# A change to a kernel

A Trainium2 kernel in Tile. Each change is traced through the code before it is run; then its result is given, and at the end why.

## The inputs

From the reference program:

~~~python
D_MODEL = 1024
BATCH = 1
SEQ = 1024
DEPTH = 1
GRID_W = 64
HEAD_DIM = 64
NA_HEADS = 8
NA_KH_MAX = 8
NA_KW = 16
NA_WIDTH = NA_HEADS * HEAD_DIM
SWA_Q_HEADS = 8
SWA_KV_HEADS = 2
SWA_WINDOW = 128
SWA_BLOCK = 128
SWA_Q_WIDTH = SWA_Q_HEADS * HEAD_DIM
SWA_KV_WIDTH = SWA_KV_HEADS * HEAD_DIM
ROPE_THETA = 500000.0
ROPE_DIM = HEAD_DIM // 4
D_FF = 4 * D_MODEL
IN_WIDTH = 3 * NA_WIDTH + SWA_Q_WIDTH + 2 * SWA_KV_WIDTH + 2 * D_MODEL
IN_SPLITS = [
    NA_WIDTH,
    2 * NA_WIDTH,
    3 * NA_WIDTH,
    3 * NA_WIDTH + SWA_Q_WIDTH,
    3 * NA_WIDTH + SWA_Q_WIDTH + SWA_KV_WIDTH,
    3 * NA_WIDTH + SWA_Q_WIDTH + 2 * SWA_KV_WIDTH,
    3 * NA_WIDTH + SWA_Q_WIDTH + 2 * SWA_KV_WIDTH + D_MODEL,
]
DEEPNORM_ALPHA = (2.0 * DEPTH) ** 0.25
DEEPNORM_BETA = (8.0 * DEPTH) ** -0.25
LN_EPS = 1e-5
MASK_VALUE = -1e30
kernel_name = "hybrid_natten_swa_gated_deepnorm_encoder"
_drawn_inputs = setup_inputs
def setup_inputs(seed: int = 0) -> dict:
    key = jax.random.key(seed)
    ks = jax.random.split(key, 24)
    f32 = jnp.float32
    beta = DEEPNORM_BETA
    def nrm(k, shape, scale):
        return jax.random.normal(k, shape, f32) * scale
    col_scale = jnp.concatenate([
        jnp.ones((2 * NA_WIDTH,), f32), jnp.full((NA_WIDTH,), beta, f32),
        jnp.ones((SWA_Q_WIDTH + SWA_KV_WIDTH,), f32), jnp.full((SWA_KV_WIDTH,), beta, f32),
        jnp.ones((2 * D_MODEL,), f32)])
    w_in = nrm(ks[1], (DEPTH, D_MODEL, IN_WIDTH), D_MODEL ** -0.5) * col_scale
    return {
        "x": jax.random.normal(ks[0], (BATCH, SEQ, D_MODEL), f32),
        "ln0_g": 1.0 + nrm(ks[2], (D_MODEL,), 0.05),
        "ln0_b": nrm(ks[3], (D_MODEL,), 0.02),
        "w_in": w_in,
        "b_in": nrm(ks[4], (DEPTH, IN_WIDTH), 0.02),
        "na_rpb": nrm(ks[5], (DEPTH, NA_HEADS, 2 * NA_KH_MAX - 1, 2 * NA_KW - 1), 0.1),
        "swa_sink": nrm(ks[6], (DEPTH, SWA_Q_HEADS), 0.5),
        "w_branch_na": nrm(ks[7], (DEPTH, NA_WIDTH, D_MODEL), NA_WIDTH ** -0.5 * beta),
        "w_branch_swa": nrm(ks[8], (DEPTH, SWA_Q_WIDTH, D_MODEL), SWA_Q_WIDTH ** -0.5 * beta),
        "w_out": nrm(ks[9], (DEPTH, D_MODEL, D_MODEL), D_MODEL ** -0.5 * beta),
        "b_out": nrm(ks[10], (DEPTH, D_MODEL), 0.02),
        "ln1_g": 1.0 + nrm(ks[11], (DEPTH, D_MODEL), 0.05),
        "ln1_b": nrm(ks[12], (DEPTH, D_MODEL), 0.02),
        "w_ff1": nrm(ks[13], (DEPTH, D_MODEL, D_FF), D_MODEL ** -0.5 * beta),
        "b_ff1": nrm(ks[14], (DEPTH, D_FF), 0.02),
        "w_ff2": nrm(ks[15], (DEPTH, D_FF, D_MODEL), D_FF ** -0.5 * beta),
        "b_ff2": nrm(ks[16], (DEPTH, D_MODEL), 0.02),
        "ln2_g": 1.0 + nrm(ks[17], (DEPTH, D_MODEL), 0.05),
        "ln2_b": nrm(ks[18], (DEPTH, D_MODEL), 0.02),
    }
def setup_inputs(seed=0):
    import zlib
    import numpy as np
    out = dict(_drawn_inputs(seed))
    spreads = {}
    factors = {'ln0_b': 2.981,
     'b_in': 8.0,
     'na_rpb': 8.0,
     'swa_sink': 8.0,
     'w_branch_na': 3.9,
     'w_branch_swa': 5.052,
     'w_out': 3.07,
     'b_out': 3.455,
     'ln1_b': 2.88,
     'b_ff1': 6.77,
     'b_ff2': 3.496,
     'ln2_b': 2.908}
    for name, (base, spread) in spreads.items():
        noise = np.random.default_rng([zlib.crc32(name.encode()), seed]).standard_normal(out[name].shape)
        drawn = base * np.exp(spread * noise) if base else spread * noise
        out[name] = __import__('jax').numpy.asarray(drawn.astype(out[name].dtype))
    for name, factor in factors.items():
        out[name] = (out[name] * factor).astype(out[name].dtype)
    return out
~~~

## The kernel

This version passes the check below. Parts that the changes do not touch are left out, as marked.

~~~python
import math
from contextlib import ExitStack
import numpy as np
import concourse.bass as bass
import concourse.tile as tile
from concourse import mybir
from concourse._compat import with_exitstack
F32 = mybir.dt.float32
F32R = mybir.dt.float32r
AF = mybir.ActivationFunctionType
ALU = mybir.AluOpType
P = 128
D = 1024
S = 1024
NK = D // P
GW = 64
ROWS = S // GW
NCG = 8
DFF = 4096
ALPHA = 2.0 ** 0.25
EPS = 1e-5
NEG = -1e30
C_QK = 0
C_V = 8
C_QB = 12
C_KB = 16
C_VB = 17
C_G = 18
C_F1 = 34
C_G1 = 66
C_B1 = 74
C_G0 = 82
C_B0 = 90
C_R = 98
C_S = 146
N_PAR = 154
B_V = 8
N_AHEAD = 4
D_W = 6, 12
D_NA = 4
# ... lines 41 to 57 stand in the diff
TC = {}
MANUAL = {mybir.EngineType.PE, mybir.EngineType.Activation, mybir.EngineType.DVE, mybir.EngineType.Pool,
          mybir.EngineType.SP}
NQ = 4
STEPS = ((1, "a"), (2, "b"), (6, "a"), (5, "c"), (7, "a"), (3, "c"), (4, "a"))
N_HEAD = 4
PSB = dict(mm=2, s=2, t=2, o=2)
SWAP = [(i + 8) % 16 if i < 16 else i for i in range(32)]
@with_exitstack
def encoder_block(ctx, tc, x, w_in, w_br, w_out, w_ff1, w_ff2, par, rows, rpbp,
                  ident_d, masks_d, rope_d, out):
    nc = tc.nc
    PE, ACT, DVE, POOL = nc.tensor, nc.scalar, nc.vector, nc.gpsimd
    def b32(ap):
        return ap.bitcast(F32)
    cp = ctx.enter_context(tc.tile_pool(name="const", bufs=1))
    r3p = ctx.enter_context(tc.tile_pool(name="r3p", bufs=1))
    r1x, wx = ExitStack(), ExitStack()
    r1p = r1x.enter_context(tc.tile_pool(name="r1p", bufs=1))
    wp = wx.enter_context(tc.tile_pool(name="wp", bufs=3))
    pp = ctx.enter_context(tc.tile_pool(name="pp", bufs=2, space=bass.MemoryType.PSUM))
    dp = ctx.enter_context(tc.tile_pool(name="dp", bufs=1, space=bass.MemoryType.DRAM))
    pstags = ("mm", "s", "t", "o")
    def psum(tag):
        return pp.tile([P, 512], F32, tag=tag, name=f"ps_{tag}", bufs=PSB[tag])
    mhalf = cp.tile([P, 1], F32, name="mhalf")
    POOL.memset(mhalf, -0.5)
    def row_bc(i):
        return rows[i].partition_broadcast(P)
    xn1_d = dp.tile([NCG, P, D], F32, name="xn1_d")
    rr_d = dp.tile([4, D], F32, name="rr_d")
    xr0_d = dp.tile([NCG, P, D], F32, name="xr0_d")
    xr_d = dp.tile([NCG, P, D], F32, name="xr_d")
    us_d = [dp.tile([7, P, 4, 512], F32, name=f"us_d{g}") for g in range(NQ)]
    sg_d = dp.tile([8, 2, 2, P, 512], F32, name="sg_d")
    e_d = dp.tile([8, 8, 31, 24], F32, name="e_d")
    xv = x.rearrange("(g t) d -> g t d", g=NCG)
    ov = out.rearrange("(g t) d -> g t d", g=NCG)
    def ln_stats(z, pool, tag):
        st = pool.tile([P, 2, 6], F32, tag=tag + "st", name="st", bufs=2)
        mv = pool.tile([P, 4], F32, tag=tag + "mv", name="mv", bufs=3)
        for i in range(2):
            DVE.bn_stats(out=st[:, i, :], in_=z[:, i * 512:(i + 1) * 512])
        DVE.bn_aggr(out=mv[:, 0:2], in_=st)
        DVE.tensor_scalar(out=mv[:, 2:3], in0=mv[:, 1:2], scalar1=EPS, scalar2=None, op0=ALU.add)
        POOL.tensor_tensor(out=mv[:, 3:4], in0=mv[:, 2:3], in1=mhalf, op=ALU.pow)
        return mv
    n_w = [0, 2]
    def w_pair(shape=(P, 8, P)):
        i = n_w[0] % n_w[1]
        n_w[0] += 1
        return [wp.tile(list(shape), F32R, tag=f"{t}{i}", name=t, bufs=1) for t in ("whi", "wlo")]
    W_ENG = dict(v=DVE, p=POOL)[W_ON]
    def dma_w(src):
        raw = wp.tile([P, 8, P], F32, tag="raw", name="raw", bufs=2)
        nc.sync.dma_start(raw, src)
        return raw
    hT = r1p.tile([P, 2, NK, S], F32R, tag="r1", name="hT")
    ln = r3p.tile([P, 8, D], F32, tag="r3", name="ln")
    x1p = ctx.enter_context(tc.tile_pool(name="x1p", bufs=1, side="right", reuse_waits="tile"))
    actx = ExitStack()
    ap = actx.enter_context(tc.tile_pool(name="ap", bufs=2, reuse_waits="tile"))
    def normalise(z, mv):
        POOL.tensor_scalar(out=mv[:, 2:3], in0=mv[:, 0:1], scalar1=mv[:, 3:4], scalar2=-1.0,
                           op0=ALU.mult, op1=ALU.mult)
        ACT.activation(z, z, AF.Identity, bias=mv[:, 2:3], scale=mv[:, 3:4])
    def ln0_load(half):
        for g in range(half * 4, half * 4 + 4):
            if g == 0:
                for n in range(2):
                    nc.sync.dma_start(ln[:, g, n * 512:(n + 1) * 512], xv[g][:, n * 512:(n + 1) * 512])
            else:
                nc.sync.dma_start(ln[:, g, :], xv[g])
    ln0_load(0)
    ident = cp.tile([P, P], F32, name="ident")
    nc.scalar.dma_start(ident, ident_d)
    prm = cp.tile([P, N_PAR], F32, name="prm")
    nc.sync.dma_start(prm, par)
    snk8 = cp.tile([P, 8], F32, name="snk8")
    def residual_rows():
        t = cp.tile([P, 4, 8], F32, name="rrow")
        for i, (x_, b_) in enumerate(((0, None), (1, 2), (3, None), (4, 5))):
            src = prm[:, C_R + 8 * x_:C_R + 8 * x_ + 8]
            POOL.tensor_scalar(out=t[:, i, :], in0=src, scalar1=ALPHA, scalar2=None, op0=ALU.mult)
            if b_ is not None:
                POOL.tensor_tensor(out=t[:, i, :], in0=t[:, i, :], in1=prm[:, C_R + 8 * b_:C_R + 8 * b_ + 8], op=ALU.add)
        nc.sync.dma_start(rr_d.rearrange("r (p j) -> p r j", j=8), t)
    r01 = x1p.tile([P, 2, D], F32, tag="m", name="r01")
    def residual0(n):
        m = n // 2
        if n % 2 == 0 and m < 4:
            z, ns = ln[:, m // 2, m % 2 * 512:(m % 2 + 1) * 512], slice(m % 2 * 512, (m % 2 + 1) * 512)
            for r, op in enumerate((ALU.mult, ALU.add)):
                DVE.tensor_tensor(out=z, in0=z, in1=r01[:, r, ns], op=op)
        elif n % 2 == 0 and m < 4 + NCG:
            nc.sync.dma_start(xr0_d[m - 4], ln[:, m - 4, :])
    ln_mv = {}
    def ln0_stats(g):
        mv = ln_mv[g] = ln_stats(ln[:, g, :], cp, "l0")
        POOL.tensor_scalar(out=mv[:, 2:3], in0=mv[:, 0:1], scalar1=mv[:, 3:4], scalar2=-1.0,
                           op0=ALU.mult, op1=ALU.mult)
    def ln0_norm(g, on_dve=False):
        z, mv = ln[:, g, :], ln_mv[g]
        if on_dve:
            DVE.tensor_scalar(out=z, in0=z, scalar1=mv[:, 0:1], scalar2=mv[:, 3:4], op0=ALU.subtract, op1=ALU.mult)
        else:
            ACT.activation(z, z, AF.Identity, bias=mv[:, 2:3], scale=mv[:, 3:4])
    zero = ap.tile([P, 512], F32R, tag="q", name="zero", bufs=3)
    DVE.memset(b32(zero), 0.0)
    idle_ps = psum("mm")
    def warm(n):
        for _ in range(n):
# ... lines 170 to 176 stand in the diff
        cs = slice(half * 512, (half + 1) * 512)
        ps = ln_ps[half, k]
        tag = ("vt", "pth", "x2", "ptl")[k % 4]
        t = ap.tile([P, 512], F32, tag=tag, name="t", bufs=2 if tag[0] == "p" else 1)
        ACT.activation(t, ps, AF.Identity, bias=prm[:, C_B0 + k:C_B0 + k + 1], scale=prm[:, C_G0 + k:C_G0 + k + 1])
        DVE.tensor_copy(hT[:, 0, k, cs], t)
        (POOL if k in LO_ON[half] else DVE).tensor_tensor(out=hT[:, 1, k, cs], in0=t, in1=b32(hT[:, 0, k, cs]),
                                               op=ALU.subtract)
    def h_perm(part, k, half):
        return hT[:, part, k, half * 512:(half + 1) * 512]
    def nat(t, half):
        return t.rearrange("p (r g c) -> p g r c", g=NCG, c=8)[:, half * 4:half * 4 + 4]
    def grp(t):
        return t.rearrange("p (g r c) -> p g r c", r=ROWS, c=8)
    def gemm3(ps, w, act, nk=NK, k0=0, first=True, last=True):
        hi, lo = w
        for k in range(nk):
            f, l = first and k == 0, last and k == nk - 1
            PE.matmul(ps, hi[:, k0 + k, :], act(0, k), start=f, stop=False)
            PE.matmul(ps, hi[:, k0 + k, :], act(1, k), start=False, stop=False)
            PE.matmul(ps, lo[:, k0 + k, :], act(0, k), start=False, stop=l)
    def gemm3_steps(ps, w, act):
        hi, lo = w[:2]
        for k in range(NK):
            for i, (a, b) in enumerate(((hi, 0), (hi, 1), (lo, 0))):
                yield
                PE.matmul(ps, a[:, k, :], act(b, k), start=(k == 0 and i == 0), stop=(k == NK - 1 and i == 2))
    later = []
    def defer(*fns, pe=False):
        later.append([fns[0], fns[1:], pe])
    def flush(pe=True):
        for e in list(later):
            if e[0] <= 0 and (pe or not e[2]):
                later.remove(e)
                e[1][0]()
                if e[1][1:]:
                    defer(*e[1][1:])
    def proj_v(w, bias, store):
        vv = ap.tile([P, 8, 2, 2, 64], F32R, tag="vv", name="vv")
        store.append(vv)
        for half in range(2):
            ps = psum("mm")
            yield from gemm3_steps(ps, w, lambda part, k: h_perm(part, k, half))
            vt = ap.tile([P, 512], F32, tag="vt", name="vt", bufs=1)
            ACT.activation(vt, ps, AF.Identity, bias=bias, scale=1.0)
            defer(D_V, lambda vt=vt, half=half: turn_v(vv, vt, half), pe=True)
    def proj_swa_v(w, bias, store):
        vv = ap.tile([P, 8, 2, 2, 64], F32R, tag="vv", name="vv")
        store.append(vv)
        vt = [ap.tile([P, 512], F32, tag=t, name="vt") for t in ("pth", "ptl")]
        for half in range(2):
            ps = psum("mm")
            yield from gemm3_steps(ps, w, lambda part, k: h_perm(part, k, half))
            for i in range(2):
                ACT.activation(vt[i].rearrange("p (r g c) -> p g r c", g=NCG, c=8)[:, half * 4:half * 4 + 4],
                               grp(ps)[:, :, i * 8:(i + 1) * 8], AF.Identity, bias=bias, scale=1.0)
        for i in range(2):
            defer(D_V + 4 * i, lambda i=i: turn_v(vv, vt[i], i), pe=True)
    def turn_v(vv, vt, half):
        pt = psum("t")
        for i in range(4):
            PE.transpose(pt[:, i * P:(i + 1) * P], vt[:, i * P:(i + 1) * P], ident)
        pv = pt.rearrange("p (g h f) -> p g h f", g=4, h=2)
        hh = vv[:, half * 4:half * 4 + 4, :, 0, :]
        ACT.copy(hh, pv)
        DVE.tensor_tensor(out=vv[:, half * 4:half * 4 + 4, :, 1, :], in0=pv, in1=b32(hh), op=ALU.subtract)
    def cols(c0):
        return w_in[B_V + (c0 - 1024) // P]
    def cols_na(h):
        return w_in[h]
    def proj_na_qk(h, w, store):
        q = ap.tile([P, S], F32R, tag="q", name="q", bufs=3)
        kh = ap.tile([P, S], F32R, tag="kh", name="kh")
        kl = ap.tile([P, S], F32R, tag="kl", name="kl")
        store.append((q, kh, kl))
        bq, bk = prm[0:64, C_QK + h:C_QK + h + 1], prm[64:P, C_QK + h:C_QK + h + 1]
        for half in range(2):
            cs = slice(half * 512, (half + 1) * 512)
            ps = psum("mm")
            yield from gemm3_steps(ps, w, lambda part, k: h_perm(part, k, half))
            def evac(cs=cs, ps=ps):
                ACT.activation(q[0:64, cs], ps[0:64, :], AF.Identity, bias=bq, scale=1.0)
                ACT.activation(kh[64:P, cs], ps[64:P, :], AF.Identity, bias=bk, scale=1.0)
                ACT.activation(kh[0:64, cs], ps[64:P, :], AF.Identity, bias=bk, scale=1.0)
            def evac2(cs=cs, ps=ps):
                DVE.scalar_tensor_tensor(out=q[64:P, cs], in0=ps[0:64, :], scalar=bq, in1=b32(q[0:64, cs]),
                                         op0=ALU.add, op1=ALU.subtract)
                DVE.scalar_tensor_tensor(out=kl[64:P, cs], in0=ps[64:P, :], scalar=bk, in1=b32(kh[64:P, cs]),
                                         op0=ALU.add, op1=ALU.subtract)
                DVE.tensor_copy(kl[0:64, cs], b32(kl[64:P, cs]))
            defer(0, evac, D_NA, evac2)
    mk = ap.tile([P, 640], F32, tag="mk", name="mk", bufs=1)
    bd = ap.tile([P, 384], F32, tag="x1", name="bd")
    rt = ap.tile([P, 2, S], F32, tag="vv", name="rt")
    def na_bias(h):
        tb = ap.tile([P, 16, 3, 8], F32, tag="x2", name="tb", bufs=1)
        for r in range(16):
            nc.sync.dma_start(tb[r * 8:(r + 1) * 8].rearrange("p a g c -> p a (g c)"),
                              e_d[h, :, 15 - r:31 - r, :])
        POOL.tensor_scalar(out=tb, in0=tb, scalar1=8.0, scalar2=None, op0=ALU.mult)
        bm = ap.tile([P, 896], F32, tag="x1", name="bm")
        for o, g0, n, m in ((0, 0, 3, mk[:, 0:384]), (384, 1, 2, mk[:, 384:640]), (640, 0, 2, mk[:, 384:640])):
            for g in range(n):
                POOL.tensor_tensor(
                    out=bm[:, o + g * P:o + (g + 1) * P].rearrange("p (a c) -> p a c", c=8),
                    in0=tb[:, :, g0 + g, :],
                    in1=m[:, g * P:(g + 1) * P].rearrange("p (a c) -> p a c", c=8), op=ALU.add)
        def bias_of(j):
            return bm[:, 384:640] if j == 0 else bm[:, 640:896] if j == 7 else bm[:, 0:384]
        return bias_of
    n_rope = [0]
    def rope(ps, bias, half, then, late=D_ROPE):
        cs = slice(half * 512, (half + 1) * 512)
        b = []
        def evac():
            tag = ("x2", "wlo2")[n_rope[0] % 2]
            n_rope[0] += 1
            b.append((ap if tag == "x2" else wp).tile([P, 512], F32, tag=tag, name="qf", bufs=1))
            ACT.activation(b[0], ps, AF.Identity, bias=bias, scale=1.0)
        def turn():
            qf = b[0]
            qs = ap.tile([P, 512], F32, tag="vt", name="qs", bufs=1)
            DVE.stream_shuffle(qs, qf, SWAP)
            POOL.tensor_tensor(out=qf, in0=qf, in1=rt[:, 0, cs], op=ALU.mult)
            POOL.tensor_tensor(out=qs, in0=qs, in1=rt[:, 1, cs], op=ALU.mult)
            POOL.tensor_tensor(out=qf, in0=qf, in1=qs, op=ALU.add)
        hi, lo = then
        defer(0, evac, late[0], turn, late[1], lambda: hi(b[0]), late[2], lambda: lo(b[0]))
    def proj_swa_k(w, store):
        khs = [ap.tile([P, S], F32R, tag="kh", name="kh") for _ in range(2)]
        kls = [ap.tile([P, S], F32R, tag="kl", name="kl") for _ in range(2)]
        store.append((khs, kls))
        for half in range(2):
            ps = psum("mm")
            yield from gemm3_steps(ps, w, lambda part, k: h_perm(part, k, half))
            def hi(kf, half=half):
                for i in range(2):
                    a, b = slice(i * 64, i * 64 + 64), slice(64 - i * 64, 128 - i * 64)
                    ACT.copy(nat(khs[i][a], half), grp(kf[a]))
                    ACT.copy(nat(khs[i][b], half), grp(kf[a]))
            def lo(kf, half=half):
                for i in range(2):
                    a, b = slice(i * 64, i * 64 + 64), slice(64 - i * 64, 128 - i * 64)
                    DVE.tensor_tensor(out=nat(kls[i][a], half), in0=grp(kf[a]), in1=nat(b32(khs[i][a]), half),
                                      op=ALU.subtract)
                    DVE.tensor_copy(nat(kls[i][b], half), nat(b32(kls[i][a]), half))
            rope(ps, prm[:, C_KB:C_KB + 1], half, (hi, lo))
    def proj_swa_q(hp, w, store):
        qs = [ap.tile([P, S], F32R, tag="q", name="q", bufs=3) for _ in range(2)]
        store.extend(qs)
        for half in range(2):
            ps = psum("mm")
            yield from gemm3_steps(ps, w, lambda part, k: h_perm(part, k, half))
            def hi(qf, half=half):
                for i in range(2):
                    a = slice(i * 64, i * 64 + 64)
                    ACT.copy(nat(qs[i][a], half), grp(qf[a]))
            def lo(qf, half=half):
                for i in range(2):
                    a, b = slice(i * 64, i * 64 + 64), slice(64 - i * 64, 128 - i * 64)
                    DVE.tensor_tensor(out=nat(qs[i][b], half), in0=grp(qf[a]), in1=nat(b32(qs[i][a]), half),
                                      op=ALU.subtract)
            rope(ps, prm[:, C_QB + hp:C_QB + hp + 1], half, (hi, lo), D_ROPE2 if hp else D_ROPE)
    def band(j):
        return bd[:, 128:384] if j == 0 else bd[:, 0:256] if j == 7 else bd
    def gate_w(gi, f):
# ... lines 343 to 352 stand in the diff
    def gate_ahead(i):
        def both(w):
            yield from gate_half(i, w, 0)
            yield from gate_half(i, w, 1)
        return gate_w(i % 2, 8 - N_AHEAD + i // 2), both
    def blocks(todo):
        todo = list(todo)
        got = {}
        def fetch(j):
            raw = dma_w(todo[j][0])
            def split_hi():
                if j not in got:
                    got[j] = w_pair()
                    ACT.copy(got[j][0], raw)
            def split_lo():
                if len(got[j]) == 2:
                    got[j].append(0)
                    W_ENG.tensor_tensor(out=got[j][1], in0=raw, in1=b32(got[j][0]), op=ALU.subtract)
            def both():
                split_hi()
                split_lo()
            defer(D_W[0], split_hi, D_W[1], split_lo)
            return both
        force = {0: fetch(0)}
        yield
        for j, (_, run) in enumerate(todo):
            force[j]()
            if j + 1 < len(todo):
                force[j + 1] = fetch(j + 1)
            yield from run(got[j])
    swa_kv, swa_v, swa_q, na_qk, na_v = [], [], [], [], []
    class Head:
        def __init__(self, n):
            self.n = n
            self.pairs = {}
        def get(self):
            n = self.n
            if n < 8:
                khs, kls = swa_kv[0]
                return (swa_q[n], khs[n // 4], kls[n // 4]), swa_v[0], n // 4, band, n, 4 + n // 2, (n % 2) * 64
            h = n - 8
            return na_qk[h], na_v[h // 2], h % 2, na_bias_of[h], None, h // 2, (h % 2) * 64
    na_bias_of = {}
    heads = [Head(n) for n in range(16)]
    def part_a(s):
        hd, t = heads[s // 4], s % 4
        (q, kh, kl), _, _, bias_of, sink_h, _, _ = hd.get()
        st = ap.tile([P, 8], F32, tag="st", name="st", bufs=4)
        pns = []
        for i in range(2):
            j = 2 * t + i
            c0, c1 = max(j - 1, 0), min(j + 2, 8)
            n = (c1 - c0) * P
            ps = psum("s")
            PE.matmul(ps[:, :n], q[:, j * P:(j + 1) * P], kh[:, c0 * P:c1 * P], start=True, stop=False)
            PE.matmul(ps[:, :n], q[:, j * P:(j + 1) * P], kl[:, c0 * P:c1 * P], start=False, stop=True)
            p = ap.tile([P, 384], F32, tag="ss", name="ss", bufs=6)
            DVE.tensor_tensor_reduce(out=p[:, :n], in0=ps[:, :n], in1=bias_of(j), scale=1.0, scalar=NEG,
                                     op0=ALU.add, op1=ALU.max, accum_out=st[:, i:i + 1])
            pns.append((p, n, c0))
        if sink_h is None:
            DVE.tensor_scalar(out=st[:, 2:4], in0=st[:, 0:2], scalar1=-0.125, scalar2=None, op0=ALU.mult)
        else:
            DVE.tensor_scalar(out=st[:, 2:4], in0=st[:, 0:2], scalar1=snk8[:, sink_h:sink_h + 1],
                              scalar2=-0.125, op0=ALU.max, op1=ALU.mult)
        hd.pairs[t] = pns, st
    def part_e(s):
        if s >= 64:
# ... lines 421 to 442 left out
    def part_b(s, between):
# ... lines 444 to 446 left out
        for c in range(max(2 * t - 1, 0), min(2 * t + 3, 8)):
            for i in range(2):
                if abs(2 * t + i - c) <= 1:
                    order.append((c, i))
# ... lines 451 to 454 left out
        for a, b in ((0, cut), (cut, len(order))):
            pt = psum("t")
            for u in range(a, b):
                c, i = order[u]
                p, n, c0 = pns[i]
                PE.transpose(pt[:, (u - a) * P:(u - a + 1) * P], p[:, (c - c0) * P:(c - c0 + 1) * P], ident)
            pts.append((a, b, pt[:, :(b - a) * P].rearrange("p (u f) -> p u f", f=P)))
        for a, b, pv in pts:
            ACT.copy(pth[:, a:b, :], pv)
        between()
        for a, b, pv in pts:
            DVE.tensor_tensor(out=ptl[:, a:b, :], in0=pv, in1=b32(pth[:, a:b, :]), op=ALU.subtract)
        hd.pairs[t] = order, pth, ptl
    def part_c(s):
        hd, t = heads[s // 4], s % 4
        order, pth, ptl = hd.pairs[t]
        _, vv, vi, _, _, o_chunk, o_row = hd.get()
        if t % 2 == 0:
            hd.po = psum("o")
        po = hd.po
        runs = []
        for u, (c, i) in enumerate(order):
            if runs and runs[-1][0] == c:
                runs[-1][2] += 1
            else:
                runs.append([c, u, 1, i])
        runs.sort(key=lambda r: -r[2])
        runs.append(runs.pop(1))
        cols_ = (t % 2) * 256
        nmm = 0
        for c, u, w, i in runs:
            cc = slice(cols_ + i * P, cols_ + (i + w) * P)
            vs = vv[:, c, vi, :, :].rearrange("p a f -> p (a f)")
            main = (po[:, cc], vs, pth[:, u:u + w, :].rearrange("p u f -> p (u f)"))
            corr = (po[0:64, cc], vs[:, 0:64], ptl[:, u:u + w, :].rearrange("p u f -> p (u f)"))
            nmm += 1
            lastrun = nmm == len(runs)
            for m in ((corr, main) if lastrun else (main, corr)):
                PE.matmul(*m, start=(nmm == 1 and m is main), stop=(lastrun and m is main))
        if t % 2 == 1:
            oo = oT[o_row:o_row + 64, o_chunk, (t // 2) * 512:(t // 2 + 1) * 512]
            def evac():
                ACT.copy(oo, po[64:P, :])
                DVE.tensor_tensor(out=oo, in0=po[0:64, :], in1=oo, op=ALU.add)
            if s == 63:
                last_evac.append(evac)
            else:
                evac()
    def fills():
        def na_v_of(hp):
            return (cols(1024 + hp * P),
                    lambda w: proj_v(w, prm[:, C_V + hp:C_V + hp + 1], na_v))
        def na_qk_of(h):
            return cols_na(h), lambda w: proj_na_qk(h, w, na_qk)
        def swa_q_of(hp):
            return cols(1536 + hp * P), lambda w: proj_swa_q(hp, w, swa_q)
        yield cols(2048), lambda w: proj_swa_k(w, swa_kv)
        yield cols(2176), lambda w: proj_swa_v(w, prm[:, C_VB:C_VB + 1], swa_v)
        yield swa_q_of(0)
        for i in range(3):
            yield swa_q_of(i + 1)
            for j in N_GATES[i]:
                yield gate_ahead(j)
        for j in N_GATES[3]:
            yield gate_ahead(j)
        yield na_v_of(0)
        yield na_qk_of(0)
        for h in range(1, 8):
            yield na_qk_of(h)
            if h % 2 == 1 and h < 7:
                yield na_v_of(h // 2 + 1)
        for j in N_GATES[4]:
# ... lines 527 to 548 stand in the diff
            for _ in range(n):
                if next(fill, "end") == "end":
                    for e in later:
                        e[0] = 0
                    flush()
                    return
                for e in later:
                    e[0] -= 1
        next(fill)
        nc.sync.dma_start(rt, rope_d)
# ... lines 559 to 575 stand in the diff
                residual_rows()
                for r in range(2):
                    nc.sync.dma_start(r01[:, r, :], rr_d[r].partition_broadcast(P))
            if ST0 <= i < ST0 + 4:
                ln0_stats(4 + i - ST0)
            if NO0 <= i < NO0 + 4:
                ln0_norm(4 + i - NO0, i - NO0 in NO_DVE)
            for (h, w), lag in lags:
                j = i - lag - h * NK
                if 0 <= j < NK:
                    if j == 0:
                        next(gates[h][w])
                    for _ in range(3):
                        next(gates[h][w], None)
            flush()
# ... lines 591 to 598 stand in the diff
            part = [int(n * SPLIT[0]), int(n * SPLIT[1])]
            part.append(n - sum(part))
            if 0 <= s + 1 < 64:
                part_a2(s + 1)
            if s + 2 < 64:
                part_a(s + 2)
            pump(part[0])
            if before_b:
                before_b()
            if 0 <= s < 64:
                part_b(s, lambda: part_e(s + 2))
            elif s < 0:
                part_e(s + 2)
            flush(False)
            pump(part[1])
            if before_c:
                before_c()
            if s >= 1:
                part_c(s - 1)
            flush()
            pump(part[2])
        for n in range(0, N_PRE, 4):
            pump(4)
            flush()
            if n % 12 == 0 and n < 96:
                nc.sync.dma_start(e_d[:, n // 12, :, :], rpbp[:, :, 7 - n // 12:31 - n // 12])
            residual0(n // 4)
        oT = r3p.tile([P, 8, S], F32, tag="r3", name="oT")
        K1, K2, T1, T2 = slice(0, 4), slice(4, 8), slice(0, 512), slice(512, 1024)
# ... lines 628 to 634 stand in the diff
        for H in range(16):
            if H >= 7 and H - 7 < 8:
                na_bias_of[H - 7] = na_bias(H - 7)
            for i in range(4):
                steps(4 * H - 2 + i, counts[H] // 4)
                if H == 15:
                    if i == 2:
                        head_w0(0)
                    if i == 0:
                        g1 = x1p.tile([P, 4, 512], F32, tag="m", name="g1")
                    else:
                        s1_sum(i - 1)
        graw, gT2, gw, gout, gbank = {}, {}, {}, {}, {}
        gtags = []
        def g_load(p):
            graw[p] = gt[:, 1].rearrange("p (c k n) -> p c k n", c=2, n=P) if p == 3 else \
                xps[p % 2].tile([P, 2, 8, P], F32, tag="m", name="graw")
        def g_fetch(p, c):
            nc.sync.dma_start(graw[p][:, c], cols(2304 + p // 2 * D + p % 2 * 256 + c * P))
        def gB(p, r, c):
            return graw[p][:, c - 1, 4 * (r - 1):4 * r, :]
        def g_sums(p, i):
            def sub(out, a, b):
                DVE.tensor_tensor(out=out, in0=a, in1=b, op=ALU.subtract)
            if i == 6:
                gT2[p] = gp.tile([P, 4, P], F32, tag="ts", name="gT2")
                sub(gB(p, 1, 1), gB(p, 1, 2), gB(p, 1, 1))
                sub(gT2[p], gB(p, 2, 2), gB(p, 1, 1))
            elif i == 7:
                sub(gB(p, 1, 2), gB(p, 2, 2), gB(p, 1, 2))
            elif i == 4:
                sub(gB(p, 2, 1), gB(p, 2, 1), gT2[p])
        def g_src(p, i):
            return gT2[p] if i == 6 else gB(p, *{1: (1, 1), 2: (2, 1), 5: (1, 1), 7: (1, 2), 3: (2, 2), 4: (2, 1)}[i])
        def g_hi(p, i, src=None):
            gtags.append(gtags.pop(0))
            t = gw[p, i] = wp.tile([P, 2, 4, P], F32R, tag=gtags[-1], name="gw", bufs=1)
            ACT.copy(t[:, 0], g_src(p, i) if src is None else src)
        def g_lo(p, i, src=None):
            t = gw[p, i]
            DVE.tensor_tensor(out=t[:, 1], in0=g_src(p, i) if src is None else src, in1=b32(t[:, 0]), op=ALU.subtract)
        def g_mm(p, i):
            which = dict(STEPS)[i]
            first = i in (1, 2, 5)
            if first:
                gbank[p, which] = psum(("mm", "mm", "o", "o")[p] if which == "a" else {"b": "s", "c": "t"}[which])
            ps, w, act = gbank[p, which], gw[p, i], gop[GOP[i]]
            for k in range(4):
                for m, (a, b) in enumerate(((0, 0), (0, 1), (1, 0))):
                    PE.matmul(ps, w[:, a, k, :], act[:, b, k, :], start=(first and k == 0 and m == 0),
                              stop=(k == 3 and m == 2), skip_group_check=True)
        GOP = {1: "A11", 2: "A12", 3: "S4", 4: "A22", 5: "S1", 6: "S2", 7: "S3"}
        gop = dict(A11=hT[:, :, K1, T1], A12=hT[:, :, K2, T1], A22=hT[:, :, K2, T2], S3=hT[:, :, K1, T2])
        def g_prep(p, i, src=None):
            g_hi(p, i, src)
            g_lo(p, i, src)
        def head_prep(p, i):
            g_prep(p, i, heads_w[p][:, 4 * (i - 1):4 * i, :])
        head_w0(1)
        x = n_w[0] % 2
        gtags += ["wlo2", f"whi{x}", f"wlo{x}", f"whi{1 - x}", f"wlo{1 - x}", "whi2"]
        head_prep(0, 1)
        head_prep(0, 2)
        steps(62, TAIL)
        assert x == n_w[0] % 2
        steps(63, TAIL, lambda: g_mm(0, 1))
        head_prep(1, 1)
        steps(64, TAIL, None, lambda: g_mm(0, 2))
# ... lines 703 to 705 left out
        x0p = ctx.enter_context(tc.tile_pool(name="x0p", bufs=1, side="right", reuse_waits="tile"))
# ... lines 707 to 718 left out
        def form_hi(n, src):
            ACT.copy(gop[n][:, 0], src)
# ... lines 721 to 723 left out
        def g_after(p, i):
# ... lines 725 to 727 left out
            if i in take_:
                n, ps = take_[i]
                gout[p, n] = gp.tile([P, 512], F32, tag="go", name="go", bufs=4)
                ACT.copy(gout[p, n], ps)
# ... lines 732 to 750 left out
        def o_hi(c):
            src, hi, lo = o_views(c)
            ACT.copy(hi, src)
# ... lines 754 to 845 left out
        def b_split(f):
            i = (2, x, 1 - x)[f % 3]
            w = bws[f] = [wp.tile([P, 8, P], F32R, tag=f"{t}{i}", name=t, bufs=1) for t in ("whi", "wlo")]
            ACT.copy(w[0], braw[f])
# ... lines 850 to 890 left out
        mp = mctx.enter_context(tc.tile_pool(name="mp", bufs=6, reuse_waits="tile"))
        mx = r3p.tile([P, 8, S], F32, tag="r3", name="mx")
        wo = r1p.tile([P, 2, NK, D], F32R, tag="r1", name="wo")
# ... lines 894 to 900 left out
        def split_mx(g):
            m = xps[g % 2].tile([P, 2, 8, P], F32R, tag="m", name="m")
            mhl[g] = m[:, 0], m[:, 1]
            ACT.copy(m[:, 0], mx[:, :, tok(g)])
            DVE.tensor_tensor(out=m[:, 1], in0=mx[:, :, tok(g)], in1=b32(m[:, 0]), op=ALU.subtract)
        sg, sgs = {}, [(f, gi, half) for f in range(8) for half in range(2) for gi in range(2)]
        def sg_load():
            f, gi, half = k = sgs.pop(0)
            s_ = sg[k] = mp.tile([P, 512], F32, tag="sg", name="sg")
            nc.sync.dma_start(s_, sg_d[f, gi, half])
        def sigmoid(f, gi, half):
            s_ = sg[f, gi, half]
            if f < 8 - N_AHEAD:
                ACT.activation(s_, s_, AF.Sigmoid, bias=prm[:, C_G + gi * 8 + f:C_G + gi * 8 + f + 1], scale=1.0)
            else:
                ACT.activation(s_, s_, AF.Sigmoid)
        def wo_load(k):
            raw = wo_raw[k] = wp.tile([P, D], F32, tag="raw", name="raw", bufs=2)
            nc.sync.dma_start(raw, w_out[k * P:(k + 1) * P, :])
        def wo_split(k):
            ACT.copy(wo[:, 0, k, :], wo_raw[k])
            DVE.tensor_tensor(out=wo[:, 1, k, :], in0=wo_raw[k], in1=b32(wo[:, 0, k, :]), op=ALU.subtract)
        def branch(f, half):
            both = []
            for gi, (act, tag) in enumerate(((o_na, "t"), (o_swa, "o"))):
                ps = psum(tag)
                gemm3(ps, bws[f], lambda part, k: act(part, k, half), nk=4, k0=4 * gi)
                s_ = sg[f, gi, half]
                both.append(s_)
                DVE.tensor_tensor(out=s_, in0=ps, in1=s_, op=ALU.mult)
# ... lines 931 to 964 left out
    wq = qx.enter_context(tc.tile_pool(name="wq", bufs=1, side="right", reuse_waits="tile"))
# ... lines 966 to 980 left out
    def out_mm(g, n, k0, k1):
        ns = slice(n * 512, (n + 1) * 512)
        if k0 == 0:
            pss[g, n] = psum(pstags[n])
        ps, (mh, ml) = pss[g, n], mhl[g]
        for k in range(k0, k1):
            PE.matmul(ps, mh[:, k, :], wo[:, 0, k, ns], start=(k == 0), stop=False)
            PE.matmul(ps, mh[:, k, :], wo[:, 1, k, ns], start=False, stop=False)
            PE.matmul(ps, ml[:, k, :], wo[:, 0, k, ns], start=False, stop=(k == NK - 1))
# ... lines 990 to 1005 left out
    def turn(g):
        for q in range(2):
            ps = tps[g, q] = psum("t")
# ... lines 1009 to 1021 left out
    def split_op(n, src, ts_):
        hi, lo = ops[n][:, 0, :, ts_], ops[n][:, 1, :, ts_]
        ACT.copy(hi, src)
# ... lines 1025 to 1043 left out
    def split_t(slot, src):
# ... lines 1045 to 1048 left out
        ACT.copy(hi, src)
# ... lines 1050 to 1052 left out
    def take():
        ring.append(ring.pop(0))
        return ring[-1]
    def head_w(p):
        raw = wq.tile([P, 8, P], F32, tag="raw", name="raw", bufs=2)
        nc.sync.dma_start(raw.rearrange("p (r k) c -> p r k c", r=2), w_ff1[p][:, :, 0])
        return raw
    def head_split(p, i, raw):
        slot = take()
        split_t(slot, raw[:, 4 * (i - 1):4 * i, :])
        tws[p, i] = slot
    banks = {}
    A_TAGS = ("mm", "mm", "o", "o")
    def ff1_mm(p, i):
        which = dict(STEPS)[i]
        first = i in (1, 2, 5)
        if first:
            banks[p, which] = psum(A_TAGS[p % 4] if which == "a" else {"b": "s", "c": "t"}[which])
        ps = banks[p, which]
# ... lines 1072 to 1087 left out
    with tc.manual_schedule(engines=MANUAL):
# ... lines 1089 to 1096 left out
        raws = {}
        for g in range(NCG):
# ... lines 1099 to 1118 left out
            if g == NCG - 4:
                for p in range(2):
                    raws[p] = head_w(p)
            if g == NCG - 2:
                head_split(0, 1, raws[0])
                head_split(0, 2, raws[0])
                head_split(1, 1, raws[1])
                raws[2] = head_w(2)
# ... lines 1127 to 1130 left out
        def snap(p, name, ps):
            s = snaps[p, name] = sp.tile([P, 512], F32, tag="sn", name="sn", bufs=4)
            ACT.copy(s, ps)
        def store_u(p, i, src):
            nc.sync.dma_start(us_d[p // 4][i - 1, :, p % 4, :], src)
        waiting = []
# ... lines 1137 to 1139 left out
        def act_fn(p, i, n, ps, add, f):
# ... lines 1141 to 1151 left out
            waiting.append(rest_of)
# ... lines 1153 to 1179 left out
        head_split(1, 2, raws[1])
        raws[3] = head_w(3)
        head_split(2, 1, raws[2])
# ... lines 1183 to 1188 left out
        head_split(2, 2, raws[2])
# ... lines 1190 to 1193 left out
        head_split(3, 1, raws[3])
        ff1_mm(2, 1)
        head_split(3, 2, raws[3])
# ... lines 1197 to 1200 left out
        def load1(p):
            raw1[p] = [pa.tile([P, 2, 4, P], F32, tag="raw", name="raw", bufs=4) for _ in range(2)]
# ... lines 1203 to 1206 left out
        def sum1(p, i, a, b):
            t = sums[p, i] = pa.tile([P, 4, P], F32, tag="ts", name="ts", bufs=4)
# ... lines 1209 to 1226 left out
        def hi1(p, i):
            sums1(p, i)
            slot = tws[p, i] = take()
            ACT.copy(hi_lo(slot, 0), source1(p, i))
# ... lines 1231 to 1243 left out
        seq += [(p, i) for p in range(2, N_HEAD) for i, _ in STEPS[2:]]
        seq += [(p, i) for p in range(N_HEAD, NP) for i, _ in STEPS]
# ... lines 1246 to 1261 left out
        def comb_hi(n):
            ACT.copy(ops[n][:, 0], COMB[n])
# ... lines 1264 to 1299 left out
        def residual_load(m, src):
            t = rest_tile()
            nc.sync.dma_start(t, src[m // 2][:, m % 2 * 512:(m % 2 + 1) * 512])
            rest.append((m, t))
# ... lines 1304 to 1309 left out
        IDX = [i for i, _ in STEPS]
# ... lines 1311 to 1313 left out
        def turn_ring(r):
            r.append(r.pop(0))
# ... lines 1316 to 1322 left out
        def hi2(slot, src):
            ACT.copy(slot[:, :, 0, :], src)
# ... lines 1325 to 1363 left out
        def turn_over(i):
# ... lines 1365 to 1368 left out
            elif i == 2:
                tring.append(slot2("h1"))
# ... lines 1371 to 1382 left out
            elif i == 5:
                sring.append(slot2("h2"))
# ... lines 1385 to 1398 left out
        for n, (p, i) in enumerate(seq):
# ... lines 1400 to 1406 left out
            if n == 12:
                xts.append(x1p.tile([P, 2, D], F32, tag="m", name="rr"))
                xts.append(x0p.tile([P, 4, 512], F32, tag="m", name="rst"))
# ... lines 1410 to 1430 left out
        def ff2_mm(n, j):
# ... lines 1432 to 1434 left out
            if first:
                banks2[j, which] = psum((("mm", "s") if which == "a" else ("t", "o"))[j // 2])
# ... lines 1437 to 1443 left out
        def after2(n, j):
# ... lines 1445 to 1447 left out
            if n < 7 and i in (1, 6, 5, 4):
                ACT.copy(z, ps)
# ... lines 1450 to 1498 left out
        def row_banks(r):
            rps[r] = [psum("to"[r]) for _ in range(2)]
# ... lines 1501 to 1596 left out
def _masks():
# ... lines 1598 to 1602 left out
    for g in range(3):
        d = 8 * (g - 1) + c[None, :] - c[:, None]
        inner.append(row_ok & (d >= -8) & (d <= 7))
# ... lines 1606 to 1608 left out
    for g in range(3):
        d = 128 * (g - 1) + i[None, :] - i[:, None]
        band.append(np.abs(d) <= 128)
# ... lines 1612 to 1675 left out
~~~

## The check

Each version is built for the chip and then run in the instruction-level simulator with its race detector on. The run must end, and the outputs must be finite and agree with the reference within bounds. A version can fail by a data race, a semaphore race, a deadlock, NaN or inf, wrong values, a read of memory that it has not written, or a refusal by the build. The simulator fills memory that was never written with NaN and refuses most reads of bytes that still belong to an earlier tile. Tile gives a tile its slot at its first write; tiles of one tag take their slots in the order in which the code first writes them, while other ready work may be reordered; a deadlock over slots is found when the kernel is built.

## Change 1, to the kernel above

~~~diff
--- before.py
+++ after.py
@@ -41,17 +41,18 @@
 D_ROPE = 4, 22, 8
 D_ROPE2 = 4, 40, 4
 LAG = 3
-LAG2 = 1
+W_AT = 1, 2
 HB = 2
 D_V = 20
 LO_ON = (3, 5), (1, 3, 5)
 ST0=2
 NO_DVE = ()
 NO0=4
-N_GATES = (2,), (3,), (4,), (), (5, 6, 7)
+N_FIRST = 3
+N_GATES = (3,), (4,), (5,), (), (6, 7)
 SPLIT = .25, .45
 W_ON = 'v'
-CNT = 48, 72
+CNT = 48, 68
 N_PRE = 188
 WARM = 18, 4, 4, 2, 0, 4
 TAIL = 16
@@ -170,7 +171,7 @@
             PE.matmul(idle_ps, zero[:, 0:P], zero, start=True, stop=True)
     ln_ps = {}
     def ln0_bank(half, k):
-        ln_ps[half, k] = psum(("t", "s", "o")[(half * NK + k) % 3])
+        ln_ps[half, k] = psum("ts"[(half * NK + k) % 2])
     def ln0_t(half, k, g):
         PE.transpose(ln_ps[half, k][:, g * P:(g + 1) * P], ln[:, half * 4 + g, k * P:(k + 1) * P], ident)
     def ln0_turn(half, k):
@@ -343,10 +344,13 @@
         return cols(2304 + gi * D + f * P)
     def gate_half(i, w, half):
         f, gi = 8 - N_AHEAD + i // 2, i % 2
-        ps = psum("mm")
+        ps = psum("o" if i == 2 else "mm")
         yield from gemm3_steps(ps, w, lambda part, k: h_perm(part, k, half))
         def evac():
-            s_ = wp.tile([P, 512], F32, tag="wlo2" if i == 1 else "whi2", name="sa", bufs=1)
+            if i < N_FIRST:
+                s_ = ap.tile([P, 512], F32, tag="kh", name="sa")
+            else:
+                s_ = wp.tile([P, 512], F32, tag="whi2", name="sa", bufs=1)
             ACT.activation(s_, ps, AF.Identity, bias=prm[:, C_G + gi * 8 + f:C_G + gi * 8 + f + 1], scale=1.0)
             nc.sync.dma_start(sg_d[f, gi, half], s_)
         defer(0, evac)
@@ -527,22 +531,23 @@
             yield gate_ahead(j)
     with tc.manual_schedule(engines=MANUAL):
         raws = [dma_w(gate_w(i, 8 - N_AHEAD)) for i in range(2)]
+        raws.append(ap.tile([P, 8, P], F32, tag="kl", name="raw"))
+        nc.sync.dma_start(raws[2], gate_w(0, 9 - N_AHEAD))
         ln0_load(1)
         warm(WARM[0])
         for g in range(4):
             ln0_stats(g)
             ln0_norm(g, g == 3)
-            for k in range(6):
+            for k in range(4):
                 if g == 0:
                     ln0_bank(0, k)
                 if g < 3:
                     ln0_t(0, k, g)
             warm(WARM[g + 1])
-        ws = [w_pair(), w_pair()]
+        ws = [w_pair(), w_pair(), [wp.tile([P, 8, P], F32R, tag=t, name=t, bufs=1) for t in ("whi2", "wlo2")]]
         def split_lo(i):
             DVE.tensor_tensor(out=ws[i][1], in0=raws[i], in1=b32(ws[i][0]), op=ALU.subtract)
-        for i in range(2):
-            ACT.copy(ws[i][0], raws[i])
+        ACT.copy(ws[0][0], raws[0])
         split_lo(0)
         fill = blocks(fills())
         def pump(n):
@@ -559,17 +564,20 @@
         nc.sync.dma_start(bd, masks_d[:, 640:1024])
         nc.sync.dma_start(mk, masks_d[:, 0:640])
         gates = [[gate_half(i, w, half) for i, w in enumerate(ws)] for half in range(2)]
-        lags = ((0, 0), LAG), ((0, 1), LAG + LAG2), ((1, 0), LAG + HB)
+        lags = ((0, 0), LAG), ((0, 1), LAG + 1), ((0, 2), LAG + 2), ((1, 0), LAG + HB)
         for i in range(2 * NK + LAG + HB):
             if i < NK or NK + HB <= i < 2 * NK + HB:
                 h, k = (0, i) if i < NK else (1, i - NK - HB)
-                if i >= 6:
+                if i >= 4:
                     ln0_bank(h, k)
-                for g in range(0 if i >= 6 else 3, 4):
+                for g in range(0 if i >= 4 else 3, 4):
                     ln0_t(h, k, g)
                 ln0_turn(h, k)
+            if i in W_AT:
+                j = 1 + W_AT.index(i)
+                ACT.copy(ws[j][0], raws[j])
+                split_lo(j)
             if i == 2:
-                split_lo(1)
                 warm(WARM[5])
             if i == NK:
                 POOL.tensor_scalar(out=snk8, in0=prm[:, C_S:C_S + 8], scalar1=8.0, scalar2=None, op0=ALU.mult)
@@ -591,8 +599,12 @@
         for e in later:
             e[0] = 0
         flush()
-        for _ in gates[1][1]:
-            pass
+        for j in range(1, N_FIRST):
+            for _ in gates[1][j]:
+                pass
+            for e in later:
+                e[0] = 0
+            flush()
         next(fill)
         last_evac = []
         def steps(s, n, before_b=None, before_c=None):
@@ -628,7 +640,7 @@
         def s1_sum(i):
             DVE.tensor_tensor(out=g1, in0=b32(hT[:, 0, K1, T2]) if i == 0 else g1,
                               in1=b32(hT[:, 0, K2, T2] if i == 0 else hT[:, 1, (K1, K2)[i - 1], T2]), op=ALU.add)
-        counts = [CNT[0]] * 8 + [CNT[1]] * 8
+        counts = [CNT[0]] * 8 + [CNT[1]] * 4 + [CNT[1] - 4] * 4
         heads_w = []
         def head_w0(p):
             heads_w.append(dma_w(cols(2304 + p * 256)))
~~~

### Trace

1. The diff by hunk.
- Constants: `LAG2` goes; `W_AT`, `N_FIRST` arrive; `N_GATES` and `CNT[1]` change.
- `ln0_bank` rotates PSUM tags t, s instead of t, s, o.
- `gate_half` takes bank tag "o" for gate 2. Its `sa` goes to tag "kh" for gates 0 to 2, else "whi2".
- Head: a third raw weight in tag "kl", a third pair in "whi2"/"wlo2", and four chunks transposed ahead instead of six.
- Main head loop: gate (0,2) at `LAG + 2`, bounds 6→4, splits at i=1 and i=2.
- Drain: gates (1,1) and (1,2), each followed by a flush.
- `counts`: 48×8, 68×4, 64×4.

2. Is every gate still computed once, with its own weights? The head does 0, 1, 2; `N_GATES` gives 3, 4, 5, then 6, 7. For i=2, f=8-4+1=5 and gi=0, and the load is `gate_w(0, 9 - N_AHEAD)` = `gate_w(0, 5)`. It stores to `sg_d[5, 0, half]`. All eight (f, gi) pairs from f=4 on are covered.

3. The `ln0_bank` banks: k=0..3 give t, s, t, s, two per tag, which equals `PSB`. At i=4, k=4 takes t again. `ln0_turn(0, 0)` at i=0 has already evacuated the first t bank. For i<4 only g=3 remains, matching `range(0 if i >= 4 else 3, 4)`; for i≥4 all four groups are transposed. Half 1 begins at i=10 with (8+0)%2=0, continuing the alternation.

4. Do the gate banks block? `idle_ps` holds one mm bank until `warm(WARM[5])` at i=2. Gate (0,0) opens at i=3 on the other, and gate (0,1) at i=4 on the released one. Each `next` triple does one k, so (0,0) ends at i=10, (0,1) at 11, (0,2) at 12, with evacuation in that trip's `flush()`. Gate (1,0) opens at 13, after (0,0) was evacuated, and ends at 20, the last trip of range(21). Its chunk k was turned at i=10+k and is read at 13+k. Gate 2 uses the two "o" banks, which nothing else there uses now. `hd.po` takes "o" only after them.

5. Are weights written before the matmuls read them? `split_lo(0)` precedes the loop. At i=1, j=1+0 splits `ws[1]`, first read at i=4; at i=2, j=2 splits `ws[2]`, first read at i=5. Raws 0 and 1 fill the two "raw" slots. The first `next(fill)` loads a third raw and waits only on raw 0's two readers, issued already. The next fetch comes after the drain, when raw 1 has been read. `raws[2]` lies in "kl", 8×128×4 = 4096 bytes, the size of `kl` itself. The second `kls` tile gets its slot after `split_lo(2)`.

6. "whi2"/"wlo2" in pool `wp`: `g_hi` and `b_split` already need 4096 bytes each there, so no growth. The lo half is last read by gate (1,2), drained before any `pump`. Rope's `qf` on "wlo2" and gate 3's `sa` on "whi2" therefore follow it in issue order, and the tile release supplies the wait.

7. The "kh" tag gets six `sa` tiles of 2048 bytes in 4096-byte slots, bufs=2. The third, at i=12, waits for the store of the first, issued at i=10; that store takes its data only from ACT. Then come the two `khs`. No cycle.

8. The drain: before it, `flush()` runs fill block 0's `split_hi`, taking pair 0 after gate (1,0) finished issuing. In the j=1 trip, all `later` entries become 0, so `split_lo` of block 0 runs early. Gate (1,0) was its last old reader. `len(got[j]) == 2` makes later forcing harmless. The (1,1) evacuation runs in the same flush, and j=2 repeats for (1,2). Before `next(fill)`, nothing of the gates is pending.

9. Does the slower pace read a projection too early? Fill blocks were 24×48=1152 steps and now are 23×48=1104. Pumped before TAIL: 188+384+272+256=1100, leaving 4, as before (188+960=1148). Block positions up to `na_qk` 7 do not move, since `N_GATES[0:4]` keeps its lengths. `na_qk` h ends at 528, 576, 672, 720, 816, 864, 960, 1008. Heads 8 to 15 start at 572, 640, 708, 776, 844, 908, 972, 1036.

10. The tightest is head 14: 972 against 960 plus deferred work. Step i=3 of H=13 starts at 956 with parts 4, 7, 5. After 960 the last matmul is issued, `evac` is deferred at 0, and `flush(False)` runs it and defers `evac2` by 4. `pump(7)` brings that to -3, and `flush()` after `part_c` runs it. `part_a(56)` comes in the next step, so q, kh and kl are all written. Head 13 has 44 steps and head 12 has 28. V blocks end far earlier: v3 at 912, with its turn 20 steps on, serves head 14.

11. Slot reuse of "kh" by `na_qk` h+2: half 0 ends at 648, 696, 792, 840, 936, 984. The last `part_a` of heads 8 to 13 comes at 623, 691, 759, 827, 892, 956. Each write follows the reads it must wait for.

12. One w_pair fewer: 2+23=25, so x becomes 1 instead of 0. `gtags` and `b_split` are written in x and 1-x. The last block used n=24, pair 0 = 1-x, so `whi{x}` is the older, free pair. The assertion compares x with an `n_w` that no new block advances.

13. Left-out lines could name `LAG2` again; the printed uses are all replaced. Operands remain ACT and DVE on SBUF and PSUM, and PE into PSUM.

14. No fault was found. The riskiest new access is head 14's read of `na_qk` 6 under the smaller counts, closed by the `flush()` after `pump(part[1])`. The forecast is a pass.

Verdict before the run: it passes the check (chance of passing: 90 in 100).

### Result

The version deadlocked.

~~~text
DeadlockException: Deadlock detected!
Tile vt_2983 (needed by I-2984, InstActivation from kernel.py::222) is waiting for a slot of tag 'vt' (without tag= or offset=, a tile's tag is its name) of pool 'ap' (bufs=1); all of that tag's slots are held by vt_2893.
Tile ps_t_3024 (needed by I-3025, InstMatmult from kernel.py::239) is waiting for a slot of tag 't' of pool 'pp' (bufs=2); all of that tag's slots are held by ps_t_2996, ps_t_3000.
Tile raw_3407 (needed by I-3408, InstDMACopy from kernel.py::114) is waiting for a slot of tag 'raw' (without tag= or offset=, a tile's tag is its name) of pool 'wp' (bufs=2); all of that tag's slots are held by raw_2985, raw_3193.
Tile bm_3343 (needed by I-3344, InstTensorTensor from kernel.py::281) is waiting for a slot of tag 'x1' of pool 'ap' (bufs=2); all of that tag's slots are held by bm_2772, bm_3058.
If the tiles on a line above must be live at the same time, raise bufs= for their tag or give some of them another tag.
  line 1683, in kernel: with tile.TileContext(nc, **TC) as tc:
~~~

## Trying a fix

`vt_2983`, the second `vt` of a `proj_v`, needs the one slot, held by `vt_2893` until its `turn_v` transposes it. ACT waits there. `part_b` then fills both "t" banks (`ps_t_2996`, `ps_t_3000`), whose ACT copies stand behind that activation, so `turn_v`'s `ps_t_3024` never gets a bank. In `na_v` 1 the halves end at 600 and 624. `D_V = 20` needs a full flush in 619 to 623. The change of `CNT` moved the flushes from 620, 638 to 617, 634, with a `part_b` at 627. `na_v` 3 slips too: 907 to 911 needed, flushes 903 and 919, `part_b` at 912. The turn must be ready earlier. `D_V = 10` reaches 472, 617, 753 and 903 for the four blocks and keeps the new counts; the `raw` and `bm` lines look like followers.

~~~diff
--- before.py
+++ after.py
@@ -44,5 +44,5 @@
 W_AT = 1, 2
 HB = 2
-D_V = 20
+D_V = 10
 LO_ON = (3, 5), (1, 3, 5)
 ST0=2
~~~

Each first-half turn is now issued before the second half's activation. The risk is a `vv` slot wanted too early: `na_v` 1 turns at 617 and `na_v` 2 at 753, each just after the `part_c` that last reads the outgoing `vv`; `na_v` 3 turns at 903, after 887. `proj_swa_v` only turns earlier, with its inputs written and "t" banks free. No space changes. A later fault hidden by this one is the remaining doubt, so a pass is likely. Chance of passing: 87 in 100.

The patched version passed the check.

The run confirms that `D_V = 10` cures the fault with the new counts kept; the patched version was not run on a chip. The fourth block's slip was counted, and no run tested it alone. The constant also moves the turns of `proj_swa_v`, which needed no change, and leaves PE less slack before each transpose. A delay for `proj_v` alone, or a second "vt" slot if space allows, is another place to mend.

## Why change 1 failed

A slot of a one-slot tag must be given back by an instruction that the next writer does not hold up, directly or through another engine. The tags and `bufs` in the code, with engine order kept under `manual_schedule`, give the rule. Before the change, pumps of 4, 8 and 6 put a full flush at 620, so the second NA V block's turn came before its next activation. Only that alignment protected it.

On a chip. The build stops while the instructions are being ordered, so no program exists and nothing reaches a chip.

The trace in hindsight. Step 10 is where it went wrong. It passes the V blocks with "V blocks end far earlier: v3 at 912, with its turn 20 steps on", testing only whether a consumer reads too early. It took the turn as issued when its count runs out, and did not ask when half 1 needs the single `vt` slot. Block positions indeed do not move, but the flush points do, and the printed `bufs=1`, `pe=True`, `flush(False)` and `SPLIT` were enough to place them.

The first and third V blocks also miss their windows under `D_V = 20`, with flushes at 484 and 770 against halves at 480 and 768. There half 1 is evacuated after `part_b`'s copies, so ACT is not blocked ahead of them and the late turn can still get a "t" bank. A missed window is therefore not enough; the place of `part_b` decides.

Step 14 names the wrong riskiest access and forecasts a pass. The 1104 steps of step 9 and its head starts hold, and they are the numbers from which the flush points follow.

To carry over. When a change alters how many steps are pumped between flushes, recompute for each deferred release of a one-slot tag whether a flush that may run it falls before the next write of that tag, and what stands between them on the same engine.
